# A change to a kernel

A Trainium2 kernel in Tile. Each change is traced through the code before it is run; then its result is given, and at the end why.

## The inputs

From the reference program:

~~~python
D_MODEL = 1024
BATCH = 1
SEQ = 1024
DEPTH = 2
GRID_W = 64
CTX_LEN = 256
Q_BLOCK = 128
ROPE_BASE = 10000.0
LN_EPS = 1e-5
RMS_EPS = 1e-6
DEEPNORM_ALPHA = (2.0 * DEPTH) ** 0.25
DEEPNORM_BETA = (8.0 * DEPTH) ** -0.25
DA_HEADS = 4
DA_QK = 64
DA_V = 128
DA_WIDTH = DA_HEADS * DA_V
DA_SCALE = DA_QK ** -0.5
MLA_HEADS = 8
MLA_Q_RANK = 256
MLA_KV_RANK = 128
MLA_NOPE = 64
MLA_ROPE = 32
MLA_V = 64
MLA_WIDTH = MLA_HEADS * MLA_V
MLA_SCALE = (MLA_NOPE + MLA_ROPE) ** -0.5
ML_HEADS = 4
ML_DH = 128
ML_WIDTH = ML_HEADS * ML_DH
ML_CONV = 5
ML_CHUNK = 128
NA_HEADS = 8
NA_DH = 64
NA_WIDTH = NA_HEADS * NA_DH
NA_ROWS = 8
NA_COLS = 16
NA_SCALE = NA_DH ** -0.5
EVEN_WIDTH = DA_WIDTH + MLA_WIDTH
ODD_WIDTH = ML_WIDTH + NA_WIDTH
EVEN_SPLIT = [DA_HEADS * DA_QK] * 4 + [DA_WIDTH, MLA_Q_RANK, MLA_KV_RANK, MLA_ROPE, EVEN_WIDTH]
ODD_SPLIT = [2 * ML_WIDTH, ML_WIDTH, ML_WIDTH, 4 * ML_HEADS, NA_WIDTH, NA_WIDTH, NA_WIDTH, ODD_WIDTH]
EVEN_IN = sum(EVEN_SPLIT)
def setup_inputs(seed: int = 0) -> dict:
    key = jax.random.key(seed)
    ks = iter(jax.random.split(key, 32))
    def nrm(shape, scale):
        return jax.random.normal(next(ks), shape, F32) * scale
    d = D_MODEL
    return {
        'x': nrm((BATCH, SEQ, d), 1.0),
        'c': nrm((BATCH, d), 1.0),
        'ctx': nrm((BATCH, CTX_LEN, d), 1.0),
        'c_ctx': nrm((d,), 1.0),
        'ada_w': nrm((DEPTH, d, 3 * d), d ** -0.5),
        'ada_b': nrm((DEPTH, 3 * d), 0.02),
        'ln_g': 1.0 + nrm((DEPTH, d), 0.01),
        'ln_b': nrm((DEPTH, d), 0.01),
        'ev_w_in': nrm((N_EVEN, d, EVEN_IN), d ** -0.5),
        'ev_b_in': nrm((N_EVEN, EVEN_IN), 0.01),
        'da_lambda': nrm((N_EVEN, 4, DA_QK), 0.1),
        'da_subln_g': 1.0 + nrm((N_EVEN, DA_V), 0.01),
        'mla_q_norm_g': 1.0 + nrm((N_EVEN, MLA_Q_RANK), 0.01),
        'mla_kv_norm_g': 1.0 + nrm((N_EVEN, MLA_KV_RANK), 0.01),
        'mla_w_uq': nrm((N_EVEN, MLA_Q_RANK, MLA_HEADS * (MLA_NOPE + MLA_ROPE)), MLA_Q_RANK ** -0.5),
        'mla_w_ukv': nrm((N_EVEN, MLA_KV_RANK, MLA_HEADS * (MLA_NOPE + MLA_V)), MLA_KV_RANK ** -0.5),
        'ev_w_out': nrm((N_EVEN, EVEN_WIDTH, d), EVEN_WIDTH ** -0.5 * DEEPNORM_BETA),
        'od_w_in': nrm((N_ODD, d, ODD_IN), d ** -0.5),
        'od_b_in': nrm((N_ODD, ODD_IN), 0.01),
        'ml_conv_w': nrm((N_ODD, ML_CONV, 2 * ML_WIDTH), ML_CONV ** -0.5),
        'ml_conv_b': nrm((N_ODD, 2 * ML_WIDTH), 0.01),
        'ml_f_bias': jnp.linspace(3.0, 6.0, ML_HEADS, dtype=F32) + nrm((N_ODD, 2, ML_HEADS), 0.01),
        'ml_norm_g': 1.0 + nrm((N_ODD, ML_WIDTH), 0.01),
        'na_rpb': nrm((N_ODD, NA_HEADS, 2 * NA_ROWS - 1, 2 * NA_COLS - 1), 0.02),
        'od_w_out': nrm((N_ODD, ODD_WIDTH, d), ODD_WIDTH ** -0.5 * DEEPNORM_BETA),
    }
def setup_inputs(seed=0):
    import zlib
    import numpy as np
    out = dict(_drawn_inputs(seed))
    spreads = {}
    factors = {'ada_b': 6.656,
     'ln_g': 4.048,
     'ln_b': 4.136,
     'ev_b_in': 8.0,
     'da_lambda': 7.164,
     'da_subln_g': 29.278,
     'mla_q_norm_g': 8.0,
     'mla_kv_norm_g': 8.0,
     'mla_w_uq': 4.413,
     'od_b_in': 8.0,
     'ml_conv_w': 4.746,
     'ml_conv_b': 64.0,
     'ml_f_bias': 3.529,
     'ml_norm_g': 64.0,
     'na_rpb': 47.964}
    for name, (base, spread) in spreads.items():
        noise = np.random.default_rng([zlib.crc32(name.encode()), seed]).standard_normal(out[name].shape)
        drawn = base * np.exp(spread * noise) if base else spread * noise
        out[name] = jnp.asarray(drawn.astype(out[name].dtype))
    for name, factor in factors.items():
        out[name] = (out[name] * factor).astype(out[name].dtype)
    return out
~~~

## The kernel

This version passes the check below. Parts that the changes do not touch are left out, as marked.

~~~python
import math
from contextlib import ExitStack
import numpy as np
import concourse.bass as bass
import concourse.tile as tile
from concourse import bass_utils, mybir
from concourse._compat import with_exitstack
F32 = mybir.dt.float32
FR = mybir.dt.float32r
AF = mybir.ActivationFunctionType
ALU = mybir.AluOpType
AX = mybir.AxisListType
PSUM = bass.MemoryType.PSUM
DRAM = bass.MemoryType.DRAM
P = 128
D = 1024
KT = D // P
NLAT = 1024
NCTX = 256
NT = NLAT + NCTX
TILES = NT // P
LT = NLAT // P
# ... lines 23 to 26 left out
ODD_IN = 4624
RMS_EPS = 1e-6
LN_EPS = 1e-5
ALPHA = 4.0 ** 0.25
# ... lines 31 to 37 stand in the diff
C_ONE = 128
C_SEL = 256
C_SELB = 258
C_LOW = C_SELB + 256
C_UPP = C_LOW + 128
C_N = C_UPP + 128
def shape_constants():
# ... lines 45 to 65 left out
    for cq in range(16):
        for ty, (c, c0) in enumerate(((cq, 0), (16 + cq, 8), (48 + cq, 32))):
            cs = min(max(c - 8, 0), 48)
# ... lines 69 to 73 left out
def hybrid_kernel(ctx, tc, t, out, dbg=None):
    nc = tc.nc
    V, S, G, T = nc.vector, nc.scalar, nc.gpsimd, nc.tensor
    dma = nc.sync.dma_start
# ... lines 78 to 80 left out
    dram = ctx.enter_context(tc.tile_pool(name="scratch", bufs=1, space=DRAM))
    cst = const.tile([P, C_N], F32, name="cst")
    dma(out=cst, in_=t["cst"])
# ... lines 84 to 94 left out
    s_y = dram.tile([KT, P, NT], F32, name="s_y")
# ... lines 96 to 99 left out
    s_bt = dram.tile([6, P, 8, 384], F32, name="s_bt")
# ... lines 101 to 124 left out
        V.tensor_copy(out=dst, in_=ps[:, :P])
# ... lines 126 to 134 left out
        V.tensor_scalar(out=subgt, in0=vt[0][:, V0["sub"]:V0["sub"] + 1], scalar1=1.0 - (0.8 - 0.6), scalar2=None,
                        op0=ALU.mult)
        G.memset(sil, 0.0)
        S.activation(out=sil[:, :, 0], in_=vt[0][:, 0:8], func=AF.Silu)
        S.activation(out=sil[:, :, 1], in_=vt[0][:, 8:16], func=AF.Silu)
    def ada_load(l, j, pool):
        r = []
        for half in range(2):
# ... lines 143 to 148 left out
        part = pool.tile([P, 512], F32, name="part", bufs=4)
        for half, w in enumerate(ws):
# ... lines 151 to 162 left out
        V.tensor_tensor(out=mods[l][:, f0:f0 + nf, :], in0=ps[:, 0:2 * nf].rearrange("p (f c) -> p f c", c=2),
                        in1=b, op=ALU.add)
# ... lines 165 to 169 left out
        dma(out=bb, in_=t["ada_b"][l:l + 1, 2 * D:3 * D].broadcast_to([2, D]))
# ... lines 171 to 175 left out
        dma(out=s_g[l], in_=bb)
    def split(hi, lo, src):
        G.tensor_copy(out=hi, in_=src)
        G.tensor_tensor(out=lo, in0=src, in1=hi.bitcast(F32), op=ALU.subtract)
    def modulated(l, xt, t0, hi, lo, pool, psum):
        n = len(xt) * P
        c = 0 if t0 < LT else 1
        for k in range(KT):
            ps = psum.tile([P, 512], F32, name="mm")
            for i, x in enumerate(xt):
                T.transpose(ps[:, i * P:(i + 1) * P], x[:, k * P:(k + 1) * P], ident)
            h = pool.tile([P, 512], F32, name="h", bufs=1 if l == 0 else 2)
            S.activation(out=h[:, :n], in_=ps[:, :n], func=AF.Identity,
                         scale=mods[l][:, 8 + k, c:c + 1], bias=mods[l][:, k, c:c + 1])
            V.tensor_copy(out=hi[:, k, :], in_=h[:, :n])
            V.tensor_tensor(out=lo[:, k, :], in0=h[:, :n], in1=hi[:, k, :].bitcast(F32), op=ALU.subtract)
    class Banks:
        def __init__(self, pool, tag, bufs):
            self.pool, self.tag, self.bufs = pool, tag, bufs
        def tile(self, shape, dt, name):
            return self.pool.tile(shape, dt, name=self.tag, bufs=self.bufs)
    ring = [ctx.enter_context(space(name="wring", bufs=1)), None]
    turn = [0]
    def weights(src, n, scale=1.0):
        src = src if isinstance(src, list) else [src]
        pool = ring[turn[0] % 2]
# ... lines 202 to 231 stand in the diff
            self.start()
            return self.queue.pop(0)
    def product(ps, ahi, alo, bhi, blo, nk=KT):
# ... lines 235 to 240 left out
    def evac(out_, in_, share=(1, 1)):
        evac_turn[0] += 1
        if evac_turn[0] % sum(share) < share[0]:
            S.copy(out=out_, in_=in_)
        else:
            V.tensor_copy(out=out_, in_=in_)
    def parts(pool, ps, rows, n, scale=1.0):
        hi = pool.tile([P, 512], FR, name="eh", bufs=2)[0:rows, :n]
        lo = pool.tile([P, 512], FR, name="el", bufs=2)[0:rows, :n]
        S.activation(out=hi, in_=ps, func=AF.Copy, scale=scale)
        V.scalar_tensor_tensor(out=lo, in0=ps, scalar=scale, in1=hi.bitcast(F32), op0=ALU.mult, op1=ALU.subtract)
        return hi.bitcast(F32), lo.bitcast(F32)
    def keys_of(tt):
        k0 = 0 if tt < LT else LT
        return k0, NT - k0 * P
    class Task:
        def __init__(self, eng, cost, emit, after, take, give):
            self.eng, self.cost, self.emit = eng, cost, emit
            self.after, self.take, self.give = [a for a in after if a is not None], list(take), list(give)
            self.end = None
    class Plan:
        def __init__(self, **buffers):
# ... lines 263 to 270 stand in the diff
            for a in task.after:
                if a.end is None:
                    return None
                t0 = max(t0, a.end + (0.0 if a.eng_used == eng else HOP))
            for b in set(task.take):
                n = task.take.count(b)
                if len(self.buffers[b]) < n:
                    return None
                t0 = max(t0, sorted(self.buffers[b])[n - 1] + HOP)
            return t0
        def run(self, depth=160):
            left = self.tasks
            self.tasks = []
            while left:
                best = None
# ... lines 286 to 294 stand in the diff
                    self.buffers[b].remove(min(self.buffers[b]))
                task.end = t0 + cost
                task.eng_used = eng
                self.free[eng] = task.end
                for b in task.give:
                    self.buffers[b].append(task.end)
                task.emit({"V": V, "A": S, "G": G, "P": T, "D": nc.sync}[eng])
    def on_vector(n):
        return 0.07 + n / 960
    def on_scalar(n, act=True):
        return (0.15 if act else 0.06) + n / 1200
    def copy_by(eng):
        return eng.copy if eng is S else eng.tensor_copy
    class Unit:
        def operands(self, pool):
            self.pool = pool
            o = pool.tile([P, 8, NT], FR, name="o")
            return [[o[:, 2 * i + a, :] for a in range(2)] for i in range(4)]
    class Differential(Unit):
        def __init__(self, h):
            self.h = h
        def load(self, pool):
            h = self.h
            r = slice(64 * (h % 2), 64 * (h % 2) + 64)
            self.q, self.kh, self.kl, _ = self.operands(pool)
            for b in range(2):
                for i in range(2):
                    hb = slice(64 * i, 64 * i + 64)
                    dma(out=self.q[b][hb, :].bitcast(F32), in_=s_qk[b][i][h // 2, r, :])
                    dma(out=self.kh[b][hb, :].bitcast(F32), in_=s_qk[2 + b][0][h // 2, r, :])
                    dma(out=self.kl[b][hb, :].bitcast(F32), in_=s_qk[2 + b][1][h // 2, r, :])
            self.v = self.pool.tile([P, TILES, P], F32, name="v")
            dma(out=self.v, in_=s_v[:, h * P:(h + 1) * P].rearrange("(a p) n -> p a n", p=P))
            self.gate = pool.tile([P, NT], F32, name="gt")
            dma(out=self.gate, in_=s_gate[h])
        def order(self):
            return [(tt,) for tt in range(TILES)]
        def plan(self, tt):
            k0, w = keys_of(tt)
            nch = w // P
            x = {}
            def cut(b, n0, nn):
                def emit(_):
                    if n0 == 0:
                        x["s", b] = psb.tile([P, 1536], F32, name="s", bufs=2)
                    s, ql = x["s", b], self.q[b][:, tt * P:(tt + 1) * P]
                    ks = slice(k0 * P + n0, k0 * P + n0 + nn)
                    T.matmul(s[:, n0:n0 + nn], ql, self.kh[b][:, ks], start=True, stop=False)
                    T.matmul(s[:, n0:n0 + nn], ql, self.kl[b][:, ks], start=False, stop=True)
# ... lines 344 to 356 stand in the diff
                V.scalar_tensor_tensor(out=p1[:, :w], in0=p2[:, :w], scalar=ratio, in1=p1[:, :w],
                                       op0=ALU.mult, op1=ALU.add)
            def values(_):
                if tt == 0:
                    self.oo, self.sq = wide("oo", 2), wide("sq", 2)
                x["o"] = o = ptp.tile([P, 512], F32, name="tp")
                for c in range(nch):
                    T.matmul(o[:, :P], self.v[:, k0 + c, :], x["pt"][:, c, :], start=c == 0, stop=c == nch - 1)
            sl = slice(tt * P, (tt + 1) * P)
            def square(_):
                S.activation(out=self.sq[:, sl], in_=x["o"][:, :P], func=AF.Square)
            def gated(_):
                V.tensor_tensor(out=self.oo[:, sl], in0=x["o"][:, :P], in1=self.gate[:, sl], op=ALU.mult)
            ex = []
            for b in range(2):
                last = None
                for n0, nn in key_cuts(w):
# ... lines 374 to 382 stand in the diff
            self.last = plan.add("V", on_vector(P), gated, [o, sq], [], ["tp"])
            if tt == TILES - 1:
                self.finish()
        def finish(self):
            x = {}
            def sums(_):
                x["ms"] = ms = ptp.tile([P, 512], F32, name="tp")
                for tt in range(TILES):
# ... lines 391 to 396 stand in the diff
                V.tensor_scalar(out=rs, in0=rs, scalar1=RMS_EPS, scalar2=None, op0=ALU.add)
            def roots(_):
                rs = x["rs"]
                G.tensor_tensor(out=rs, in0=rs, in1=mhalf[:, 0:TILES], op=ALU.pow)
                G.tensor_tensor(out=rs, in0=rs, in1=self.r1, op=ALU.mult)
            last = plan.add("P", 2.1, sums, [self.last], ["tp"])
            last = plan.add("V", 0.5, means, [last], [], ["tp"])
            last = plan.add("G", 2.0, roots, [last])
            for t0, n in TG:
                def diag(_, t0=t0, n=n):
                    x["dg"] = dg = at.tile([P, 512], F32, name="dg", bufs=1)
                    for i in range(n):
                        G.tensor_scalar(out=dg[:, i * P:(i + 1) * P], in0=ident, scalar1=x["rs"][:, t0 + i:t0 + i + 1],
                                        scalar2=1.0, op0=ALU.mult, op1=ALU.mult)
                def spread(_, t0=t0, n=n):
                    x["ps"] = ps = ptp.tile([P, 512], F32, name="tp")
                    for i in range(n):
                        T.matmul(ps[:, i * P:(i + 1) * P], ones, x["dg"][:, i * P:(i + 1) * P], start=True, stop=True)
# ... lines 415 to 420 left out
                last = plan.add("G", 0.36 * n, diag, [last], ["dg"])
                last = plan.add("P", 0.215 * n, spread, [last], ["tp"], ["dg"])
                last = plan.add("V", on_vector(n * P), store, [last], [], ["tp"])
    class Latent(Unit):
        def __init__(self, p):
            self.p = p
        def load(self, pool):
            p = self.p
            self.qh, self.ql, self.kh, self.kl = [[o[0:96, :] for o in x] for x in self.operands(pool)]
            for a in range(2):
                for i, (q, k) in enumerate(((self.qh, self.kh), (self.ql, self.kl))):
                    dma(out=q[a].bitcast(F32), in_=s_mq[i][2 * p + a])
                    dma(out=k[a][0:64, :].bitcast(F32), in_=s_mk[i][p, 64 * a:64 * a + 64, :])
                    dma(out=k[a][64:96, :].bitcast(F32), in_=s_kr[i])
            self.v = self.pool.tile([P, TILES, P], F32, name="v")
            dma(out=self.v, in_=s_mv[:, p * P:(p + 1) * P].rearrange("(a p) n -> p a n", p=P))
            self.gate = pool.tile([P, NT], F32, name="gt")
            dma(out=self.gate, in_=s_gate[4 + p])
        def order(self):
            return [(tt, a) for tt in range(TILES) for a in range(2)]
        def plan(self, tt, a):
            k0, w = keys_of(tt)
# ... lines 443 to 449 left out
            def cut(n0, nn):
                def emit(_):
# ... lines 452 to 459 left out
            def top(_):
                x["m"] = highest(x["s"], w)
            def exps(_):
                x["p"], x["z"] = exponentials(x["s"], x["m"], w)
            def inverse(_):
                V.reciprocal(out=x["z"], in_=x["z"])
            def scale(_):
                G.tensor_scalar(out=x["p"][:, :w], in0=x["p"][:, :w], scalar1=x["z"], scalar2=1.0,
                                op0=ALU.mult, op1=ALU.mult)
            def values(_):
                x["o"] = o = ptp.tile([P, 512], F32, name="tp")
                for c in range(nch):
                    for b in range(2):
                        T.matmul(o[64 * b:64 * b + 64, :P], self.v[:, k0 + c, b * 64:(b + 1) * 64], pair[b]["pt"][:, c, :],
                                 start=c == 0, stop=c == nch - 1)
            def gated(_):
                i = tt % 2
                if i == 0:
                    self.yy = at.tile([P, 512], F32, name="yy", bufs=2)
                V.tensor_tensor(out=self.yy[:, i * P:(i + 1) * P], in0=x["o"][:, :P], in1=self.gate[:, qsl], op=ALU.mult)
                if i:
                    dma(out=s_y[4 + self.p, :, (tt - 1) * P:(tt + 1) * P], in_=self.yy[:, :2 * P])
# ... lines 482 to 489 stand in the diff
            if a:
                o = plan.add("P", 0.27 * nch, values, pair[0]["moved"] + x["moved"], ["tp"], ["pt", "pt"])
                plan.add("V", on_vector(P), gated, [o], [], ["tp"])
# ... lines 493 to 516 stand in the diff
    w1 = Ahead([columns1(1024, 264), lambda: weights([w_in1[:, 1288:1536], w_in1[:, 2048:2064]], 264)]
               + [columns1(j * 256, 256) for j in range(4)]
               + [columns1(2064 + j * 256, 256, DA_SCALE) for j in range(2)]
               + [columns1(2576 + j * 256, 256) for j in range(2)] + [columns1(3088 + j * 256, 256) for j in range(2)]
               + [columns1(4112 + j * 256, 256) for j in range(2)] + [columns1(1536 + j * 256, 256) for j in range(2)]
               + [columns1(3600 + j * 256, 256) for j in range(2)])
    with space(name="pa", bufs=1) as pa, space(name="wa", bufs=1) as wa, \
# ... lines 524 to 526 left out
        hhi = pa.tile([P, KT, NT], FR, name="hhi")
        hlo = pa.tile([P, KT, NT], FR, name="hlo")
        rope = pa.tile([P, LT, 192], F32, name="rope")
        vec_rows0(psa)
        with space(name="xin", bufs=1, side="right") as xp, space(name="ada", bufs=1, side="right") as ap:
            part = {}
            def load_x(tg):
                r = []
                for i in range(tg[0], tg[0] + tg[1]):
                    x = xp.tile([P, D], F32, name="xt", bufs=4)
                    src = t["x"][0][i * P:(i + 1) * P, :] if i < LT else t["ctx"][0][(i - LT) * P:(i - LT + 1) * P, :]
                    dma(out=x, in_=src)
                    r.append(x)
                return r
            ws = [ada_load(0, j, ap) for j in (0, 2)]
            part[0], part[2] = [ada_part(w, xp, psa) for w in ws]
            xs = load_x(TG[0])
            ws = [ada_load(0, j, ap) for j in (1, 3)]
            part[1], part[3] = [ada_part(w, xp, psa) for w in ws]
# ... lines 546 to 551 stand in the diff
                modulated(0, xs, TG[g][0], hhi[:, :, gs], hlo[:, :, gs], xp, pst)
                if g < 2:
                    xs = load_x(TG[g + 1])
        with space(name="za", bufs=2) as za:
            def rotate(x, cs, sn, n, half, dst):
                w = 2 * half
                a = za.tile([P, 256], F32, name="ra")[:, :n * w].rearrange("p (n w) -> p n w", w=w)
                V.tensor_tensor(out=a, in0=x, in1=cs, op=ALU.mult)
                b = za.tile([P, 256], F32, name="rb")[:, :n * w].rearrange("p (n w) -> p n w", w=w)
                G.tensor_tensor(out=b[:, :, 0:half], in0=x[:, :, half:w], in1=sn[:, :, 0:half], op=ALU.mult)
                G.tensor_tensor(out=b[:, :, half:w], in0=x[:, :, 0:half], in1=sn[:, :, half:w], op=ALU.mult)
                dst = a if dst is None else dst
                V.tensor_tensor(out=dst, in0=a, in1=b, op=ALU.add)
                return dst
            def rotate_heads(x, tt, base, n, half, dst):
                w = 2 * half
# ... lines 568 to 578 left out
            def conditioning():
                ap, part = cpool, {}
                items = [(0, 4), (0, 5), (1, 0), (1, 1), (1, 2), (1, 3), (1, 4), (1, 5)]
                ws = ada_load(*items[0], ap)
                yield
                for i, (l, j) in enumerate(items):
# ... lines 585 to 591 left out
                    yield
                lrow = ap.tile([P, 4, 64], F32, name="lrow", bufs=1)
                dma(out=lrow, in_=t["da_lambda"][0:1].rearrange("o a d -> o (a d)").broadcast_to([P, 256]))
# ... lines 595 to 598 left out
                S.activation(out=lsum, in_=lsum, func=AF.Exp)
                V.tensor_tensor(out=nlam, in0=lsum[:, 1:2], in1=lsum[:, 0:1], op=ALU.subtract)
# ... lines 601 to 603 left out
                load_rows([("qk", b_in1, 0, 8), ("o", b_in1, 1536, 4), ("qn", b_in1, 2064, 4), ("kn", b_in1, 2576, 4),
                           ("g", b_in1, 3600, 8)] + [(f"w{j}", t["ml_conv_w"][0][j], 0, 8) for j in range(5)]
                          + [("cb", t["ml_conv_b"][0], 0, 8), ("ng", t["ml_norm_g"][0], 0, 4)], V1, vt[1], rows, psa)
                yield
# ... lines 608 to 614 stand in the diff
                bias = bias_of(j * 256, 256)
                for t0, n in TG:
                    tr = []
                    if j < 4:
                        tr = [pst.tile([P, 512], F32, name="tr") for _ in range(2)]
                    for tt in range(t0, t0 + n):
                        ps = psa.tile([P, 512], F32, name="mm")
                        ah, al = tok(tt)
                        product(ps[:, :256], ah, al, lambda k: hi[:, k, :256], lambda k: lo[:, k, :256])
# ... lines 624 to 641 left out
            with space(name="cp", bufs=1, side="right") as cp:
                uq = [cp.tile([P, 2, 768], FR, name=f"uq{i}") for i in range(2)]
                for a in range(3):
                    sl = slice(a * 256, (a + 1) * 256)
                    raw = staging(512).rearrange("p (k n) -> p k n", k=2)
# ... lines 647 to 649 left out
                src = t["mla_w_ukv"][0].rearrange("p (h w) -> p h w", w=P)
                for half in range(2):
# ... lines 652 to 654 left out
                    raw = staging(512).rearrange("p (h w) -> p h w", w=64)
# ... lines 656 to 675 left out
                def compressed(t0, n):
# ... lines 677 to 728 left out
                    for i in range(n):
# ... lines 730 to 747 left out
                        last = (i, z)
                    turned(*last)
                def gate(j):
                    hi, lo = next(w0)
# ... lines 752 to 768 left out
            a0 = attn_stack.enter_context(space(name="a0", bufs=1, side="right"))
            units = [Differential(h) for h in range(4)] + [Latent(p) for p in range(4)]
            units[0].load(a0)
            gate(3)
        if dbg is not None:
            dbg("A", dict(v=s_v, gate=s_gate))
    def key_cuts(w):
        return [(n0, min(512, w - n0)) for n0 in range(0, w, 512)]
    with space(name="a1", bufs=1, side="right") as a1, space(name="at", bufs=1, side="right") as at, \
            space(name="nb", bufs=1) as nb, space(name="pst", bufs=1, space=PSUM) as psb:
        ptp = Banks(psb, "tp", 2)
        def wide(name, bufs=2):
            return at.tile([P, NT], F32, name=name, bufs=bufs)
        def highest(s, w):
# ... lines 783 to 791 stand in the diff
            moved = []
            for c0 in range(0, w // P, 4):
                m = min(4, w // P - c0)
                def group(_, c0=c0, m=m):
                    if c0 == 0:
                        x["pt"] = at.tile([P, TILES, P], F32, name="pt", bufs=4)
                    x["tp", c0] = ps = ptp.tile([P, 512], F32, name="tp")
                    for c in range(m):
                        T.transpose(ps[:, c * P:(c + 1) * P], p()[:, (c0 + c) * P:(c0 + c + 1) * P], ident)
                def move(eng, c0=c0, m=m):
                    copy_by(eng)(out=x["pt"][:, c0:c0 + m, :],
                                 in_=x["tp", c0][:, :m * P].rearrange("p (c q) -> p c q", q=P))
                last = plan.add("P", 0.11 * m, group, [last], ["tp"] + (["pt"] if c0 == 0 else []),
                                ["p"] if c0 + m == w // P else [])
                moved.append(plan.add("AV", (on_scalar(m * P, False), on_vector(m * P)), move, [last], [], ["tp"]))
            return moved
        def bias_tables():
            rp = nb.tile([120, 64], F32, name="rp")
            G.memset(rp, 0.0)
            dma(out=rp[:, 16:47], in_=t["na_rpb"][0].rearrange("h r w -> (h r) w"))
# ... lines 812 to 818 stand in the diff
            for cq in range(16):
# ... lines 820 to 828 stand in the diff
                                in1=win[:, 0, ty].unsqueeze(1).broadcast_to([P, 15, 32]), op=ALU.mult)
                V.tensor_tensor(out=tb[:, ty], in0=tb[:, ty],
                                in1=win[:, 1, ty].unsqueeze(1).broadcast_to([P, 15, 32]), op=ALU.add)
            dma(out=s_tb.rearrange("c h y n -> (c h) y n"), in_=tb.rearrange("p y r w -> p y (r w)"))
            yield
            for hf in range(2):
                for ty in range(3):
                    for rq in range(8):
                        r = 8 * hf + rq
                        rs = min(max(r - 4, 0), 8)
                        k0 = rs - 4 * hf
                        r0 = rs - r + 7
                        dma(out=s_bt[3 * hf + ty, rq * 16:(rq + 1) * 16, :, k0 * 32:(k0 + 8) * 32],
                            in_=s_tb[:, :, ty, r0 * 32:(r0 + 8) * 32])
# ... lines 843 to 879 stand in the diff
        l = o.l
        with space(name=f"po{l}", bufs=1) as po, space(name=f"pso{l}", bufs=1, space=PSUM) as pso:
            mm, tr = Banks(pso, "mm", 4), Banks(pso, "tr", 4)
            if ln is None:
                ln = [po.tile([P, D], F32, name=k) for k in ("lg", "lb")]
                for k, x in zip(("ln_g", "ln_b"), ln):
                    dma(out=x, in_=t[k][l:l + 1, :].broadcast_to([P, D]))
            o.y.append([po.tile([P, KT, P], FR, name=f"y{x}") for x in "hl"])
            gb = [None]
            def begin(tt):
                if tt % LT == 0:
# ... lines 891 to 897 stand in the diff
            def half(tt, j, r, st, gb):
                yh, yl = o.y[tt % 2]
                js = slice(j * 512, (j + 1) * 512)
                ps = mm.tile([P, 512], F32, name="mm")
                product(ps, lambda k: yh[:, k, :], lambda k: yl[:, k, :],
                        lambda k: o.parts[j][0][:, k, :], lambda k: o.parts[j][1][:, k, :])
                gp = po.tile([P, 512], F32, name="gp", bufs=2)
                V.tensor_tensor(out=gp, in0=ps, in1=gb[:, js], op=ALU.mult)
                V.scalar_tensor_tensor(out=r[:, js], in0=r[:, js], scalar=ALPHA, in1=gp, op0=ALU.mult, op1=ALU.add)
                V.bn_stats(out=st[:, j, :], in_=r[:, js])
            def end(tt, r, st, gb):
                mv = po.tile([P, 2], F32, name="mv", bufs=2)
                V.bn_aggr(out=mv, in_=st)
                rs = po.tile([P, 1], F32, name="rs", bufs=2)
                V.tensor_scalar(out=rs, in0=mv[:, 1:2], scalar1=LN_EPS, scalar2=None, op0=ALU.add)
                G.tensor_tensor(out=rs, in0=rs, in1=mhalf[:, 0:1], op=ALU.pow)
                nm = po.tile([P, 1], F32, name="nmo", bufs=2)
                V.scalar_tensor_tensor(out=nm, in0=mv[:, 0:1], scalar=-1.0, in1=rs, op0=ALU.mult, op1=ALU.mult)
                S.activation(out=r, in_=r, func=AF.Identity, scale=rs, bias=nm)
                G.tensor_tensor(out=r, in0=r, in1=ln[0], op=ALU.mult)
                V.tensor_tensor(out=r, in0=r, in1=ln[1], op=ALU.add)
                dma(out=store(tt), in_=r)
                after(tt, r, po, tr)
            first = []
# ... lines 922 to 928 stand in the diff
                    half(tt, 0, *x)
                half(tt, 1, *x)
                end(tt, *x)
    hidden_stack = ctx.enter_context(ExitStack())
    hp = hidden_stack.enter_context(space(name="hid", bufs=1))
    h1 = [[hp.tile([P, KT, 512], FR, name=f"h{i}") for i in range(2)]]
    ready = []
    def hidden(tt, r, pool, psum):
        ready.append(r)
        if len(ready) == 2 and tt < 4:
            o = slice((tt - 1) % 4 * P, (tt % 4 + 1) * P)
            hi, lo = h1[tt // 4]
            modulated(1, ready, tt - 1, hi[:, :, o], lo[:, :, o], pool, psum)
            ready.clear()
    output(out0, TILES,
# ... lines 944 to 1150 left out
    h1.append([hp.tile([P, KT, 512], FR, name=f"h{i}") for i in range(2)])
# ... lines 1152 to 1155 left out
    for key, c0, n, m in (("o", 0, 4, -1.0), ("g", 4, 4, -1.0), ("qn", 8, 4, DA_SCALE)):
        V.tensor_scalar(out=nbias[:, c0:c0 + n], in0=vt[1][:, V1[key]:V1[key] + n], scalar1=m, scalar2=None, op0=ALU.mult)
    def tok(tt):
        hi, lo = h1[tt // 4]
# ... lines 1160 to 1162 left out
        t0, n = tg
# ... lines 1164 to 1172 left out
        def bias_of(c0, n, b, at=0):
# ... lines 1174 to 1219 left out
                        V.tensor_scalar(out=acc[:, d0:d0 + n], in0=zc[:, s0 - 2:s0 - 2 + n], scalar1=col1("w0", f),
                                        scalar2=col1("cb", f), op0=ALU.mult, op1=ALU.add)
# ... lines 1222 to 1278 left out
    with space(name="nf", bufs=1, side="right") as nf, space(name="psf", bufs=1, space=PSUM) as psf:
# ... lines 1280 to 1312 left out
            def __init__(self, h):
                self.h = h
            def load(self):
                p, a = self.h // 2, self.h % 2
                r = slice(64 * a, 64 * a + 64)
                self.q = nf.tile([P, NLAT], FR, name="q", bufs=2)
                self.kh = nf.tile([P, NT], FR, name="kh", bufs=2)
                self.kl = nf.tile([P, NT], FR, name="kl", bufs=2)
                for i in range(2):
                    hb = slice(64 * i, 64 * i + 64)
                    dma(out=self.q[hb, :].bitcast(F32), in_=s_qn[i][p, r, :])
                    dma(out=self.kh[hb, :].bitcast(F32), in_=s_kn[0][p, r, :])
                    dma(out=self.kl[hb, :].bitcast(F32), in_=s_kn[1][p, r, :])
                self.bias = nf.tile([P, 6, 384], F32, name="bt", bufs=2)
                dma(out=self.bias, in_=s_bt[:, :, self.h, :].rearrange("y p n -> p y n"))
                if a == 0:
                    sh = self.shared
                    cs = slice(p * P, (p + 1) * P)
                    sh["v"] = nf.tile([P, 4, 4, P], F32, name="vn", bufs=1)
                    for g in range(4):
                        for i in range(4):
                            dma(out=sh["v"][i * 32:(i + 1) * 32, g], in_=vsrc[i][c0s[g]:c0s[g] + 32][:, :, cs])
                    sh["x"] = nf.tile([P, 2, P], F32, name="vx", bufs=1)
                    dma(out=sh["x"], in_=s_vn[NLAT:NT, cs].rearrange("(a p) n -> p a n", p=P))
                    sh["gate"] = nf.tile([P, NLAT], F32, name="ngt", bufs=1)
                    dma(out=sh["gate"], in_=s_gate[4 + p, :, 0:NLAT])
                self.v, self.x, self.gate = [self.shared[k] for k in ("v", "x", "gate")]
# ... lines 1340 to 1376 left out
                    ps = ptp.tile([P, 512], F32, name="tp")
# ... lines 1378 to 1392 left out
                o = ptp.tile([P, 512], F32, name="tp")
# ... lines 1394 to 1403 left out
        class Pipeline:
            def __init__(self):
                self.steps = []
# ... lines 1407 to 1419 left out
        units = [Neighbours(h) for h in range(8)]
        units[0].load()
        out1 = None
        for i, u in enumerate(units):
            for n, st in enumerate(u.steps()):
                if n == 1 and i + 1 < len(units):
                    units[i + 1].load()
                for _ in range(3):
                    if next(filler, 0) == 0 and out1 is None:
                        left.close()
                        hidden_stack.close()
# ... lines 1431 to 1439 stand in the diff
_NAMES = ['x', 'c', 'ctx', 'c_ctx', 'ada_w', 'ada_b', 'ln_g', 'ln_b', 'ev_w_in', 'ev_b_in', 'da_lambda', 'da_subln_g',
          'mla_q_norm_g', 'mla_kv_norm_g', 'mla_w_uq', 'mla_w_ukv', 'ev_w_out', 'od_w_in', 'od_b_in', 'ml_conv_w',
          'ml_conv_b', 'ml_f_bias', 'ml_norm_g', 'na_rpb', 'od_w_out']
def kernel(**inputs):
# ... lines 1444 to 1448 left out
    for name, a in given.items():
        arrays[f"in_{name}_dram"] = a
        aps[name] = nc.dram_tensor(f"in_{name}_dram", a.shape, mybir.dt.from_np(a.dtype), kind="ExternalInput").ap()
    out = nc.dram_tensor("out_0_dram", (NLAT, D), F32, kind="ExternalOutput").ap()
# ... lines 1453 to 1456 left out
~~~

## The check

Each version is built for the chip and then run in the instruction-level simulator with its race detector on. The run must end, and the outputs must be finite and agree with the reference within bounds. A version can fail by a data race, a semaphore race, a deadlock, NaN or inf, wrong values, a read of memory that it has not written, or a refusal by the build. The simulator fills memory that was never written with NaN and refuses most reads of bytes that still belong to an earlier tile. Tile gives a tile its slot at its first write; tiles of one tag take their slots in the order in which the code first writes them, while other ready work may be reordered; a deadlock over slots is found when the kernel is built. The race detector takes semaphore waits and drains, with what follows from them, as order. Queue order serves between TensorE's matmuls and transposes, except in the row-tile case below; on another engine it does not order a compute instruction's write after an earlier compute instruction's read, whatever the distance. It also counts as data races, when nothing orders them, two engines on one PSUM bank and 32-partition quadrant, reads included; two matmuls from different row tiles of one tiling mode into one bank and quadrant; and two Pool instructions in which different Q7 cores both read or both write the same 16 partitions, the cores being counted from each operand's start partition. A wait on an engine's compute instruction covers its earlier compute instructions. Most reads of SBUF or PSUM bytes last written under another tensor's name are refused, padding included.

## Change 1, to the kernel above

~~~diff
--- before.py
+++ after.py
@@ -31,7 +31,8 @@
 MLA_SCALE = 96.0 ** -0.5
 DA_SCALE = 0.125
 NEG = -1.0e30
-HOP = 0.2
+HOP = 0.3
+RANK = 0
 ENG = mybir.EngineType
 MANUAL = {ENG.PE, ENG.DVE, ENG.Activation, ENG.Pool}
 C_ID = 0
@@ -202,30 +203,60 @@
         turn[0] += 1
         hi = pool.tile([P, KT, WC], FR, name="whi")[:, :, :n]
         lo = pool.tile([P, KT, WC], FR, name="wlo")[:, :, :n]
+        pieces = []
         for k0 in (0, 4):
-            raw = staging(4 * n).rearrange("p (k n) -> p k n", n=n)
-            n0 = 0
-            for part in src:
-                m = part.shape[1]
-                dma(out=raw[:, :, n0:n0 + m], in_=part[k0 * P:(k0 + 4) * P].rearrange("(k p) n -> p k n", p=P))
-                n0 += m
-            halves(hi[:, k0:k0 + 4], lo[:, k0:k0 + 4], raw, scale)
-        return hi, lo
+            def loads(raw, k0=k0):
+                raw = raw.rearrange("p (k n) -> p k n", n=n)
+                n0 = 0
+                for part in src:
+                    m = part.shape[1]
+                    dma(out=raw[:, :, n0:n0 + m], in_=part[k0 * P:(k0 + 4) * P].rearrange("(k p) n -> p k n", p=P))
+                    n0 += m
+                return raw
+            pieces.append(Piece(4 * n, loads, hi[:, k0:k0 + 4], lo[:, k0:k0 + 4], scale))
+        return (hi, lo), pieces
     def staging(n):
         return ring[0].tile([P, 4 * WC], F32, name="raw")[:, :n]
-    def halves(hi, lo, raw, scale=1.0, eng=G):
-        if scale != 1.0:
-            S.activation(out=hi, in_=raw, func=AF.Copy, scale=scale)
-            V.scalar_tensor_tensor(out=lo, in0=raw, scalar=scale, in1=hi.bitcast(F32), op0=ALU.mult, op1=ALU.subtract)
-            return
+    class Piece:
+        def __init__(self, n, loads, hi, lo, scale=1.0, eng=G):
+            self.n, self.loads, self.hi, self.lo, self.scale, self.eng = n, loads, hi, lo, scale, eng
+        def load(self, _=None):
+            self.raw = self.loads(staging(self.n))
+        def high(self, _=None):
+            if self.scale != 1.0:
+                S.activation(out=self.hi, in_=self.raw, func=AF.Copy, scale=self.scale)
+            else:
+                S.copy(out=self.hi, in_=self.raw)
+        def low(self, _=None):
+            hi = self.hi.bitcast(F32)
+            if self.scale != 1.0:
+                V.scalar_tensor_tensor(out=self.lo, in0=self.raw, scalar=self.scale, in1=hi, op0=ALU.mult,
+                                       op1=ALU.subtract)
+            else:
+                self.eng.tensor_tensor(out=self.lo, in0=self.raw, in1=hi, op=ALU.subtract)
+    def at_once(pieces):
+        for piece in pieces:
+            piece.load()
+            piece.high()
+            piece.low()
+    def spread(plan, pieces, after):
+        for piece in pieces:
+            last = plan.add("D", 4.0, piece.load, after, ["raw"])
+            last = plan.add("A", on_scalar(piece.n, False), piece.high, [last])
+            plan.add("V" if piece.eng is V else "G", piece.n / 450, piece.low, [last], [], ["raw"])
+    def halves(hi, lo, raw):
         S.copy(out=hi, in_=raw)
-        eng.tensor_tensor(out=lo, in0=raw, in1=hi.bitcast(F32), op=ALU.subtract)
+        G.tensor_tensor(out=lo, in0=raw, in1=hi.bitcast(F32), op=ALU.subtract)
     class Ahead:
         def __init__(self, items):
             self.items, self.queue = list(items), []
+        def begin(self):
+            w, pieces = self.items.pop(0)()
+            self.queue.append(w)
+            return pieces
         def start(self):
             if self.items:
-                self.queue.append(self.items.pop(0)())
+                at_once(self.begin())
         def __next__(self):
             if not self.queue:
                 self.start()
@@ -263,8 +294,9 @@
             self.tasks = []
             self.free = dict.fromkeys("PVAGD", 0.0)
             self.buffers = {k: [0.0] * n for k, n in buffers.items()}
-        def add(self, eng, cost, emit, after=(), take=(), give=()):
+        def add(self, eng, cost, emit, after=(), take=(), give=(), rank=1):
             self.tasks.append(Task(eng, cost, emit, after, take, give))
+            self.tasks[-1].rank = rank
             return self.tasks[-1]
         def start(self, task, eng):
             t0 = self.free[eng]
@@ -286,9 +318,9 @@
                 for n, task in enumerate(left[:depth]):
                     for eng in task.eng:
                         t0 = self.start(task, eng)
-                        if t0 is not None and (best is None or t0 < best[0] - 1e-6):
-                            best = (t0, n, eng)
-                t0, n, eng = best
+                        if t0 is not None and (best is None or (round(t0, 4), task.rank, n) < best[:3]):
+                            best = (round(t0, 4), task.rank, n, eng)
+                t0, _, n, eng = best
                 task = left.pop(n)
                 cost = task.cost[task.eng.index(eng)] if isinstance(task.cost, tuple) else task.cost
                 for b in task.take:
@@ -344,13 +376,12 @@
                 return emit
             def exps(b):
                 def emit(_):
-                    x["p", b], x["z", b] = exponentials(x["s", b], x["m", b], w)
+                    if tt == 0 and b == 0:
+                        self.r1 = at.tile([P, TILES], F32, name="r1", bufs=2)
+                    x["p", b], x["z", b] = exponentials(x["s", b], x["m", b], w, None if b else self.r1[:, tt:tt + 1])
                 return emit
             def scale(_):
                 p1, z1, p2, z2 = x["p", 0], x["z", 0], x["p", 1], x["z", 1]
-                if tt == 0:
-                    self.r1 = at.tile([P, TILES], F32, name="r1", bufs=2)
-                V.reciprocal(out=self.r1[:, tt:tt + 1], in_=z1)
                 ratio = at.tile([P, 1], F32, name="ratio", bufs=4)
                 V.reciprocal(out=ratio, in_=z2)
                 V.scalar_tensor_tensor(out=ratio, in0=ratio, scalar=z1, in1=nlam, op0=ALU.mult, op1=ALU.mult)
@@ -374,9 +405,9 @@
                     last = plan.add("P", 2 * nn / 2400, cut(b, n0, nn), [last], ["s"] if n0 == 0 else [])
                 def top(_, b=b):
                     x["m", b] = highest(x["s", b], w)
-                last = plan.add("V", on_vector(w), top, [last])
-                ex.append(plan.add("A", on_scalar(w) + 0.1, exps(b), [last], ["p"], ["s"]))
-            last = plan.add("V", 0.5 + on_vector(w), scale, ex, [], ["p"])
+                last = plan.add("V", on_vector(w), top, [last], rank=RANK)
+                ex.append(plan.add("A", on_scalar(w) + 0.1, exps(b), [last], ["p"], ["s"], rank=RANK))
+            last = plan.add("V", 0.35 + on_vector(w), scale, ex, [], ["p"])
             moved = turned(lambda: x["p", 0], x, w, last)
             o = plan.add("P", 0.215 * nch, values, moved, ["tp"], ["pt"])
             sq = plan.add("A", on_scalar(P), square, [o])
@@ -391,6 +422,7 @@
                     T.matmul(ms[:, tt:tt + 1], self.sq[:, tt * P:(tt + 1) * P], ones[:, 0:1], start=True, stop=True)
             def means(_):
                 x["rs"] = rs = at.tile([P, TILES], F32, name="rs", bufs=2)
+                V.reciprocal(out=self.r1, in_=self.r1)
                 V.scalar_tensor_tensor(out=rs, in0=x["ms"][:, :TILES], scalar=1.0 / P, in1=self.r1,
                                        op0=ALU.mult, op1=ALU.mult)
                 V.tensor_tensor(out=rs, in0=rs, in1=self.r1, op=ALU.mult)
@@ -482,8 +514,8 @@
             last = None
             for n0, nn in key_cuts(w):
                 last = plan.add("P", 3 * nn / 2400, cut(n0, nn), [last], ["s"] if n0 == 0 else [])
-            last = plan.add("V", on_vector(w), top, [last])
-            last = plan.add("A", on_scalar(w) + 0.1, exps, [last], ["p"], ["s"])
+            last = plan.add("V", on_vector(w), top, [last], rank=RANK)
+            last = plan.add("A", on_scalar(w) + 0.1, exps, [last], ["p"], ["s"], rank=RANK)
             last = plan.add("V", 0.08, inverse, [last])
             last = plan.add("G", 0.1 + w / 1050, scale, [last])
             x["moved"] = turned(lambda: x["p"], x, w, last)
@@ -493,24 +525,29 @@
     class Output:
         def __init__(self, l, w_out, tile0):
             self.l, self.w_out, self.parts = l, w_out, []
-            self.weights(0, [tile0[:, i * 4096:(i + 1) * 4096].rearrange("p (k n) -> p k n", k=KT) for i in range(2)])
             self.y = [[tile0[:, i * 1024:(i + 1) * 1024].rearrange("p (k n) -> p k n", k=KT) for i in (8, 9)]]
+            self.first = self.weights(0, [tile0[:, i * 4096:(i + 1) * 4096].rearrange("p (k n) -> p k n", k=KT)
+                                          for i in range(2)])
         def weights(self, half, pair):
             wh, wl = pair
+            pieces = []
             for j in range(2):
                 js = slice(j * 256, (j + 1) * 256)
                 cs = slice(half * 512 + j * 256, half * 512 + (j + 1) * 256)
                 for k0 in (0, 4):
-                    raw = staging(1024).rearrange("p (k n) -> p k n", k=4)
-                    dma(out=raw, in_=self.w_out[k0 * P:(k0 + 4) * P, cs].rearrange("(k p) n -> p k n", p=P))
-                    halves(wh[:, k0:k0 + 4, js], wl[:, k0:k0 + 4, js], raw, eng=V if half else G)
+                    def loads(raw, k0=k0, cs=cs):
+                        raw = raw.rearrange("p (k n) -> p k n", k=4)
+                        dma(out=raw, in_=self.w_out[k0 * P:(k0 + 4) * P, cs].rearrange("(k p) n -> p k n", p=P))
+                        return raw
+                    pieces.append(Piece(1024, loads, wh[:, k0:k0 + 4, js], wl[:, k0:k0 + 4, js], eng=V if half else G))
             self.parts.append((wh, wl))
+            return pieces
         def load(self, tt):
-            yh, yl = self.y[tt % 2]
-            raw = staging(1024).rearrange("p (k n) -> p k n", k=KT)
-            dma(out=raw, in_=s_y[:, :, tt * P:(tt + 1) * P].rearrange("k p n -> p k n"))
-            V.tensor_copy(out=yh, in_=raw)
-            G.tensor_tensor(out=yl, in0=raw, in1=yh.bitcast(F32), op=ALU.subtract)
+            def loads(raw):
+                raw = raw.rearrange("p (k n) -> p k n", k=KT)
+                dma(out=raw, in_=s_y[:, :, tt * P:(tt + 1) * P].rearrange("k p n -> p k n"))
+                return raw
+            return [Piece(1024, loads, *self.y[tt % 2])]
     attn_stack = ctx.enter_context(ExitStack())
     def columns1(c0, n, scale=1.0):
         return lambda: weights(w_in1[:, c0:c0 + n], n, scale)
@@ -546,6 +583,7 @@
             ada_feature(0, part, 0, 8, psa)
             ada_feature(0, part, 8, 8, psa)
             w_first = weights(w_in0[:, 0:256], 256)
+            at_once(w_first[1])
             dma(out=rope, in_=t["rope"].rearrange("(a p) n -> p a n", p=P))
             for g in range(3):
                 gs = slice(TG[g][0] * P, (TG[g][0] + TG[g][1]) * P)
@@ -608,7 +646,7 @@
             cond_pieces = conditioning()
             def columns(c0, n):
                 return lambda: weights(w_in0[:, c0:c0 + n], n)
-            w0 = Ahead([lambda: w_first] + [columns(j * 256, 256) for j in range(1, 6)]
+            w0 = Ahead([lambda: (w_first[0], [])] + [columns(j * 256, 256) for j in range(1, 6)]
                        + [columns(1536 + a * 208, 208) for a in range(2)] + [columns(1952 + j * 256, 256) for j in range(4)])
             for j in range(6):
                 hi, lo = next(w0)
@@ -783,9 +821,10 @@
             nm = at.tile([P, 1], F32, name="nm", bufs=4)
             V.tensor_reduce(out=nm, in_=s[:, :w], axis=AX.X, op=ALU.max, negate=True)
             return nm
-        def exponentials(s, nm, w):
+        def exponentials(s, nm, w, z=None):
             p = wide("p", 4)
-            z = at.tile([P, 1], F32, name="zs", bufs=6)
+            if z is None:
+                z = at.tile([P, 1], F32, name="zs", bufs=6)
             S.activation(out=p[:, :w], in_=s[:, :w], func=AF.Exp, bias=nm, accum_out=z)
             return p, z
         def turned(p, x, w, last):
@@ -812,7 +851,7 @@
             dma(out=s_rp, in_=rp)
             win = nb.tile([P, 2, 3, 32], F32, name="win")
             dma(out=win, in_=t["win"])
-            neg = nb.tile([P, 384], F32, name="neg")
+            neg = nb.tile([P, 128], F32, name="neg")
             G.memset(neg, NEG)
             yield
             sk = nb.tile([P, 15, 48], F32, name="sk")
@@ -820,9 +859,17 @@
                 dma(out=sk[cq * 8:(cq + 1) * 8], in_=s_rp.rearrange("(h r) w -> h r w", h=8)[:, :, 15 - cq:63 - cq])
                 if cq % 2:
                     yield
-            for y in range(6):
-                dma(out=s_bt[y], in_=neg.unsqueeze(1).broadcast_to([P, 8, 384]))
-                yield
+            for hf in range(2):
+                first = [min(max(8 * hf + rq - 4, 0), 8) - 4 * hf for rq in range(8)]
+                for k0 in sorted(set(first)):
+                    r0 = 16 * first.index(k0)
+                    r1 = r0 + 16 * first.count(k0)
+                    for c0, c1 in ((0, 32 * k0), (32 * k0 + 256, 384)):
+                        if c0 < c1:
+                            for ty in range(3):
+                                dma(out=s_bt[3 * hf + ty, r0:r1, :, c0:c1],
+                                    in_=neg[r0:r1, 0:c1 - c0].unsqueeze(1).broadcast_to([r1 - r0, 8, c1 - c0]))
+                            yield
             tb = nb.tile([P, 3, 15, 32], F32, name="tb")
             for ty in range(3):
                 V.tensor_tensor(out=tb[:, ty], in0=sk[:, :, 16 - 8 * ty:48 - 8 * ty],
@@ -843,37 +890,41 @@
                         if rq % 2:
                             yield
         tables = bias_tables()
-        plan = Plan(s=2, p=4, pt=4, tp=2, dg=1)
+        plan = Plan(s=2, p=4, pt=4, tp=2, dg=1, raw=1)
         manual = attn_stack.enter_context(ExitStack())
         manual.enter_context(tc.manual_schedule(engines=MANUAL))
         state = {}
         def ahead(i, n):
             def emit(_):
-                if n % 2 == 0:
+                if i >= 4 and n > 2:
                     next(tables, None)
                 if n == 1 and i + 1 < len(units):
                     units[i + 1].load((a1, a0)[i % 2])
-                if i + 1 == len(units):
-                    if n == 1:
-                        state["out"] = Output(0, t["ev_w_out"][0],
-                                              a0.tile([P, 8, NT], FR, name="o").rearrange("p a n -> p (a n)"))
+            return emit
+        for i, u in enumerate(units):
+            if i + 1 == len(units):
+                done = plan.tasks[-1]
+            order = u.order()
+            for n, step in enumerate(order):
+                first = len(plan.tasks)
+                u.plan(*step)
+                if i + 1 == len(units) and n == 2:
+                    def final(_):
                         state["ln"] = [a0.tile([P, D], F32, name=k) for k in ("v", "gt")]
                         for k, x_ in zip(("ln_g", "ln_b"), state["ln"]):
                             dma(out=x_, in_=t[k][0:1, :].broadcast_to([P, D]))
-                    if n == 8:
-                        state["out"].load(0)
-                        w1.start()
-            return emit
-        for i, u in enumerate(units):
-            for n in range(len(u.order())):
-                first = len(plan.tasks)
-                u.plan(*u.order()[n])
+                    out0 = Output(0, t["ev_w_out"][0], a0.tile([P, 8, NT], FR, name="o").rearrange("p a n -> p (a n)"))
+                    spread(plan, out0.first, [done])
+                    plan.add("D", 1.0, final, [done])
+                    spread(plan, w1.begin(), [done])
+                if i + 1 == len(units) and n == 7:
+                    spread(plan, out0.load(0), [plan.tasks[-1]])
                 plan.tasks[first].emit = (lambda f, g: lambda e: (f(e), g(e)))(plan.tasks[first].emit, ahead(i, n))
         plan.run()
         manual.close()
         for _ in tables:
             pass
-        out0, ln0 = state["out"], state["ln"]
+        ln0 = state["ln"]
         if dbg is not None:
             dbg("B", dict(y=s_y))
     def output(o, ntiles, residual, store, after, ln=None):
@@ -891,7 +942,7 @@
                     gb[0] = po.tile([P, D], F32, name="gb")
                     dma(out=gb[0], in_=s_g[l, tt // LT:tt // LT + 1, :].broadcast_to([P, D]))
                 if tt:
-                    o.load(tt)
+                    at_once(o.load(tt))
                 r = po.tile([P, D], F32, name="rr", bufs=5)
                 dma(out=r, in_=residual(tt))
                 return r, po.tile([P, 2, 6], F32, name="st", bufs=2), gb[0]
@@ -922,7 +973,7 @@
             for tt in range(2):
                 first.append(begin(tt))
                 half(tt, 0, *first[tt])
-            o.weights(1, [po.tile([P, KT, 512], FR, name=f"w{x}") for x in "hl"])
+            at_once(o.weights(1, [po.tile([P, KT, 512], FR, name=f"w{x}") for x in "hl"]))
             for tt in range(ntiles):
                 x = first[tt] if tt < 2 else begin(tt)
                 if tt >= 2:
@@ -1431,9 +1482,10 @@
                         pw = ctx.enter_context(space(name="pw", bufs=1))
                         out1 = Output(1, t["od_w_out"][0],
                                       pw.tile([P, 8, NT], FR, name="o").rearrange("p a n -> p (a n)"))
+                        at_once(out1.first)
                 line.push(u, st)
         line.drain()
-        out1.load(0)
+        at_once(out1.load(0))
         if dbg is not None:
             dbg("F", dict(y1=s_y[:, :, 0:NLAT]))
     output(out1, LT, lambda tt: s_x1[tt * P:(tt + 1) * P, :], lambda tt: out[tt * P:(tt + 1) * P, :], lambda *a: None)
~~~

### Trace

1. The hunks in order.
- HOP becomes 0.3 and RANK is added.
- `weights` now returns tiles plus `Piece` objects (tags `whi`, `wlo`, `raw`). `Ahead.begin`, `spread` and `at_once` are new.
- `Plan.add` gets a rank; the pick in `run` compares (t0, rank, n).
- `Differential` writes its first sums into columns of `self.r1`, and the reciprocal moves to `means`.
- `Output` returns pieces for its weights and its `load`.
- `w_first` is emitted by `at_once`.
- `exponentials` takes z.
- `neg` shrinks to 128 columns and the `s_bt` fill is cut into bands.
- The plan gets `raw=1`; unit 7's prefetch becomes plan tasks.
- The callers in `output` and the last phase use `at_once`.

2. Is `weights` consumed correctly everywhere printed? `start` does `at_once(self.begin())` and queues only the (hi, lo) pair, so `hi, lo = next(w0)` still unpacks two. `w_first` is a (pair, pieces) tuple; its pieces are emitted by `at_once(w_first[1])`, and `lambda: (w_first[0], [])` hands over the pair with nothing left to emit. `loads` binds `k0` and `cs` as defaults, so no late binding. `halves` loses `scale` and `eng`; its remaining callers lie in lines left out, so nothing is charged.

3. New operands. `S.copy(out=self.hi, in_=self.raw)` goes SBUF to SBUF, F32 into FR, the same instruction as the old `halves`. For y, `Output.load` moves from `V.tensor_copy` to `S.copy`, with the Pool subtraction kept. `raw` holds 4*n elements: 1056 for n = 264 (`columns1(1024, 264)`), 1024 otherwise, inside the same `4 * WC` tile. All are legal.

4. The `r1` columns. Who writes them before the first read? `exps(0)` creates `self.r1` at tt = 0 and passes `self.r1[:, tt:tt + 1]` as accum_out; trips 0, 5 and 9 write columns 0, 5 and 9. `scale` reads column tt as `z1`, raw, as before. `means` inverts all ten columns, then multiplies twice; `roots` multiplies once more by the inverse. That is the same algebra as the old early reciprocal. ACT writing column 6 while DVE reads column 5 touches other bytes; a shared column is ordered by Tile's tracking.

5. Could exps of a later tile run before tt = 0 makes `r1`, or could `means` invert a column before its `scale`? First cuts have no `after` and take `s` (two buffers), so ties go by n and `s` is taken in list order: tile 0 b0, tile 0 b1, tile 1 b0. Tile 1 needs an exps of tile 0 to give one back, and tile 0 b0's has the earlier start. `means` follows `self.last`, the gated of tile 9. Among rank 1 tasks the lower n wins a tie, so scale 7 precedes scale 8 and 9; `sums` already needs every `sq` column by the same order. Rank 0 tops can overtake a scale, but two `s` and four `p` bound that: with all p taken no exps can start, so scale must be picked. Two `r1` buffers likely suffice for adjacent heads: a head has about 200 tasks and the window is 160 tasks not yet emitted.

6. Can the pick find no task (`best` None)? p full means tiles tt and tt+1 with both halves, whose scales need no buffer; Latent scales likewise. A `tp` taken by a group returns by its move, by `values` through gated. `pt` is taken in n order, pair by pair, and returned by values. `raw` is taken by load and returned by low, which depends only on its own high. Each chain of waits likely ends in a task such as a move, a gated or a low, which takes no buffer.

7. `raw` slot and issue order. The plan allows one, matching `ring[0]` with bufs=1. A load for piece 2 is emitted only after piece 1's `low`, so the slot wait of the DMA points to instructions already emitted, and no later instruction must run first. No cycle.

8. The `o` tile for `Output` is now made while the plan is built, before units 2, 4 and 6 load into `a0` under tag `o`. Is its slot taken too early? Tile gives the slot at the first write; that is `Piece.high`, emitted after `done`, unit 6's last gated. By then unit 6's cuts have been emitted: `s` goes in list order and tiles 8 and 9 have w = 256, a single cut. So no later reader of the old `o` remains behind the writer. `final` writes `v` and `gt` after `done` as well; 1024 of 1280 columns are used, and the reads span only D.

9. `w1.begin()` calls `weights` at plan-build time. `ring[turn[0] % 2]`: w0 accounts for 1+5+2+4 = 12 calls, so turn 12 picks `ring[0]`, a live pool; the assignment of `ring[1]` is left out but not needed. Its scale is 1, so `low` runs on Pool, as the "G" task says.

10. `out0.load(0)` reads `s_y[:, :, 0:128]`. Unit 7 writes those bytes in the gated of tt = 1, step 3. The spread waits for the last task of step 7, the gated of tt = 3, which is emitted later on V. Units 0 to 6 finish far earlier in the list. Read after write is thus in code order and Tile adds the DMA wait; the Trainium skill's DMA page says only the full completion semaphore orders such a read. y lands in columns 8192 to 10239 of 10240.

11. `s_bt` coverage. hf 0: k0 = 0,0,0,0,0,1,2,3; hf 1: 0,1,2,3,4,4,4,4. For k0 = 0 the band is 256..384; for 2 it is 0..64 and 320..384; for 4 only 0..128. Widths never exceed 128, the new `neg`. `index` and `count` give contiguous rows, e.g. hf 0, k0 0: rows 0..80. With the window 32*k0..32*k0+256 every column is written once. Deferring tables to units 4..7 leaves any rest to `for _ in tables`, before phase F reads.

12. Names: the local `spread` in `finish` shadows only there; `first` in the unit loop is not overwritten before `plan.tasks[first].emit`. `out1.first` is emitted straight after `out1` is made, `load(0)` after `line.drain()`.

13. Weighing: no fault followed. The riskiest new access is the in-place reciprocal of `r1` against earlier readers of `z1`; it is closed by the list order of scales ahead of `self.last`. Next is the early-made `o` tile, closed by slot at first write after `done`. The forecast is a pass, with residual doubt about unseen `halves` callers and the planner's order.

Verdict before the run: it passes the check (chance of passing: 85 in 100).

### Result

The version passed the check.

## Why change 1 passed

A near version produced NaN or inf:

~~~text
NonfiniteError: s_y_79 has 16384 nan elements, 12.5%
~~~

From that version to this one (the hunks that bear on the fault; 6 others are left out):

~~~diff
--- before.py
+++ after.py
@@ -544,9 +544,9 @@
             return pieces
         def load(self, tt):
-            yh, yl = self.y[tt % 2]
-            raw = staging(1024).rearrange("p (k n) -> p k n", k=KT)
-            dma(out=raw, in_=s_y[:, :, tt * P:(tt + 1) * P].rearrange("k p n -> p k n"))
-            V.tensor_copy(out=yh, in_=raw)
-            G.tensor_tensor(out=yl, in0=raw, in1=yh.bitcast(F32), op=ALU.subtract)
+            def loads(raw):
+                raw = raw.rearrange("p (k n) -> p k n", k=KT)
+                dma(out=raw, in_=s_y[:, :, tt * P:(tt + 1) * P].rearrange("k p n -> p k n"))
+                return raw
+            return [Piece(1024, loads, *self.y[tt % 2])]
     attn_stack = ctx.enter_context(ExitStack())
     def columns1(c0, n, scale=1.0):
@@ -910,5 +918,6 @@
                     plan.add("D", 1.0, final, [done])
                     spread(plan, w1.begin(), [done])
-                    plan.add("D", 4.0, lambda _: out0.load(0), [done])
+                if i + 1 == len(units) and n == 7:
+                    spread(plan, out0.load(0), [plan.tasks[-1]])
                 plan.tasks[first].emit = (lambda f, g: lambda e: (f(e), g(e)))(plan.tasks[first].emit, ahead(i, n))
         plan.run()
~~~

It holds because tile 0 of `s_y` is loaded only once the last unit has stored there. `out0.load(0)` reads `s_y[:, :, 0:128]`, all eight slabs. Unit 7, `Latent(3)`, fills slab 7 from `gated` at tt = 1 (step n = 3): `dma(out=s_y[4 + self.p, :, (tt - 1) * P:(tt + 1) * P], ...)`. The code hangs the load's pieces on `[plan.tasks[-1]]` at n == 7, the `gated` of tt = 3, a later V task. The store is therefore issued first, and Tile orders the read behind it.

The near version instead had `plan.add("D", 4.0, lambda _: out0.load(0), [done])`. `done` is unit 6's last task and says nothing about unit 7. The plan could emit the read before the store existed. Tile takes dependences in the order in which instructions are issued, so the store then follows the read, and never-written scratch is NaN.

The message fits: 16384 = 128 × 128 is one slab, and 12.5% is one in eight of the 131072 elements read. That the slab is slab 7 is likely; the message names only `s_y_79`. The rule comes from the check's statement on unwritten memory and from Tile's tracking in issue order. On a chip such a load would take whatever the scratch held (not run).

The trace in hindsight. The forecast was right. Step 10 decided it: gated of tt = 1 stores tokens 0 to 255, and the load waits for gated of tt = 3. Step 13 ranked the `r1` reciprocal as riskiest, but the near run broke at the load.

Step 3 is false in "1024 otherwise": the two `columns(1536 + a * 208, 208)` items give 4 × 208 = 832, still inside the tile.

Step 6 is false in "p full means tiles tt and tt+1 with both halves": `scale` gives back one `p`, and the other stays until the last transpose group, which takes `tp`; a `Latent` step holds one. Step 5's "so scale must be picked" is false for the same reason: the last transpose group of an already scaled tile also gives a `p` back. The pass settles that no deadlock follows here.

Step 2's `halves` callers and step 9's `ring[1]` rested on left-out lines; the run bears both out.

To carry over. When a prefetch from DRAM scratch becomes a planned task, check that its `after` task is emitted later than the last store to the exact slice read; a predecessor that only frees the destination buffer does not cover that.
